# A change to a kernel

A Trainium2 kernel in raw Bass. Each change is traced through the code before it is run; then its result is given, and at the end why.

## The inputs

From the reference program:

~~~python
D_MODEL = 1024
BATCH = 1
SEQ = 256
DEPTH = 4
CHUNK = 64
N_MIXERS = 3
N_LAYERS_A = (DEPTH + 2) // 3
N_LAYERS_B = (DEPTH + 1) // 3
N_LAYERS_C = DEPTH // 3
RMS_EPS = 1e-6
N_MOD = 6
D_FF = -(-8 * D_MODEL // (3 * 256)) * 256
M_D_INNER = 2 * D_MODEL
M_HEAD_DIM = 64
M_HEADS = M_D_INNER // M_HEAD_DIM
M_GROUPS = 8
M_D_STATE = 128
M_D_CONV = 4
M_CONV_DIM = M_D_INNER + 2 * M_GROUPS * M_D_STATE
M_D_IN_PROJ = M_D_INNER + M_CONV_DIM + M_HEADS
R_HEAD_DIM = 64
R_HEADS = D_MODEL // R_HEAD_DIM
R_DECAY_LORA = max(32, int(round(1.8 * D_MODEL ** 0.5 / 32)) * 32)
R_AAA_LORA = max(32, int(round(1.8 * D_MODEL ** 0.5 / 32)) * 32)
R_GATE_LORA = max(32, int(round(0.6 * D_MODEL ** 0.8 / 32)) * 32)
R_GN_EPS = 64e-5
F_HEAD_DIM = 64
F_HEADS = D_MODEL // F_HEAD_DIM
Q_BLOCK = 128
kernel_name = 'hybrid_ssd_rwkv7_fox_adaln_trunk'
~~~

The reference program's inputs, by name, type and shape:

~~~text
x: float32 [1, 256, 1024]
c: float32 [1, 1024]
ada_w: float32 [4, 1024, 6144]
ada_b: float32 [4, 6144]
norm1_w: float32 [4, 1024]
norm2_w: float32 [4, 1024]
ffn_w1: float32 [4, 1024, 2816]
ffn_w3: float32 [4, 1024, 2816]
ffn_w2: float32 [4, 2816, 1024]
m_in_w: float32 [2, 1024, 6176]
m_conv_w: float32 [2, 4, 4096]
m_conv_b: float32 [2, 4096]
m_dt_bias: float32 [2, 32]
m_A_log: float32 [2, 32]
m_D: float32 [2, 32]
m_norm_w: float32 [2, 2048]
m_out_w: float32 [2, 2048, 1024]
r_mix: float32 [1, 6, 1024]
r_w_rkv: float32 [1, 3, 1024, 1024]
r_w0: float32 [1, 1024]
r_w1: float32 [1, 1024, 64]
r_w2: float32 [1, 64, 1024]
r_a0: float32 [1, 1024]
r_a1: float32 [1, 1024, 64]
r_a2: float32 [1, 64, 1024]
r_g1: float32 [1, 1024, 160]
r_g2: float32 [1, 160, 1024]
r_k_k: float32 [1, 1024]
r_k_a: float32 [1, 1024]
r_r_k: float32 [1, 16, 64]
r_lnx_w: float32 [1, 1024]
r_lnx_b: float32 [1, 1024]
r_out_w: float32 [1, 1024, 1024]
f_qkvf_w: float32 [1, 1024, 3088]
f_fgate_b: float32 [1, 16]
f_q_norm_w: float32 [1, 64]
f_k_norm_w: float32 [1, 64]
f_out_w: float32 [1, 1024, 1024]
~~~

## The kernel

This version passes the check below. Parts that the changes do not touch are left out, as marked.

~~~python
from contextlib import ExitStack
import math
import numpy as np
import concourse.bass as bass
from concourse import mybir
ALU = mybir.AluOpType
ACT = mybir.ActivationFunctionType
AX = mybir.AxisListType
F32 = mybir.dt.float32
F32R = mybir.dt.float32r
P = 128
D = 1024
S = 256
DEPTH = 4
KD = D // P
TT = S // P
NB = 512
DFF = 2816
KF = DFF // P
# ... lines 20 to 22 left out
M_G = 8
M_H = 32
HD = 64
R_H = 16
LORA = 64
LORA_G = 160
CH = 64
NC = S // CH
# ... lines 31 to 36 stand in the diff
UNITS = 5
NADA = 24
EARLY = 4
WOVEN = 4
REFILL = (5, 9, 13, 17, 21, 26)
BEFORE_SUMS = max(EARLY + 1, WOVEN + 2)
MIXER_REDUCED = {8: 2, 10: 3, 13: 4}
NEG = -1e30
# ... lines 45 to 69 left out
def trunk(nc, t, out):
    with ExitStack() as ctx:
        def sb(name, shape):
            return ctx.enter_context(nc.sbuf_tensor(name, shape, F32))
        def sem(name):
            return ctx.enter_context(nc.semaphore(name))
# ... lines 76 to 80 left out
        def part(name, off, *shape):
            return nc.alloc_sbuf_tensor_at(name, [P, *shape], F32R, offset=base + 4 * off)
# ... lines 83 to 93 left out
        after = sb("after", [P, P])
# ... lines 95 to 108 left out
        nbias = sb("nbias", [P, M_H])
        rowb = sb("rowb", [P, 208])
        pend = sb("pend", [P, KD, NC])
        w_base = nc.sbuf_base
        assert w_base % 32 == 0
        w_hi = ctx.enter_context(nc.sbuf_tensor("w_hi", [P, UNITS, UNIT], F32R))
        w_lo = ctx.enter_context(nc.sbuf_tensor("w_lo", [P, UNITS, UNIT], F32R))
# ... lines 116 to 122 stand in the diff
        y_hi = part("y_hi", 4096, M_KT, S)
        y_lo = part("y_lo", 0, M_KT, S)
        o_hi = part("o_hi", 6144, KD, S)
        o_lo = part("o_lo", 14592, KD, S)
        ry_hi = part("ry_hi", 18432, KD, S)
        ry_lo = part("ry_lo", 20480, KD, S)
        psum_acc = [ctx.enter_context(nc.psum_tensor(f"psum_acc{i}", [P, NB], F32)) for i in range(4)]
        psum_act = [ctx.enter_context(nc.psum_tensor(f"psum_act{i}", [P, NB], F32)) for i in range(2)]
        psum_dve = [ctx.enter_context(nc.psum_tensor(f"psum_dve{i}", [P, NB], F32)) for i in range(2)]
        def carve(off, *dims):
            n = int(np.prod(dims))
            assert off + n <= ARENA, (off, n)
            v = arena[:, off:off + n]
            if len(dims) == 2:
                v = v.rearrange("p (a b) -> p a b", a=dims[0])
            elif len(dims) == 3:
                v = v.rearrange("p (a b c) -> p a b c", a=dims[0], b=dims[1])
            elif len(dims) == 4:
                v = v.rearrange("p (a b c d) -> p a b c d", a=dims[0], b=dims[1], c=dims[2])
            return v
# ... lines 143 to 149 stand in the diff
        sqz = carve(8192, M_KT, S)
        scT = carve(12288, M_G, 384)
        dec = carve(15360, 3, 384)
        gm = carve(16512, 4, 384)
        m_pieces = part("m_pieces", 18048, TT, 96)
        m_rows = part("m_rows", 18240, S)
        m_narrow = carve(8192, S)[0:M_H, :]
        f_narrow = carve(10240, S)[0:M_H, :]
        zs = carve(15360, 2, NB)
        rsm = carve(16512, 2, S)
        dtv = carve(18560, 5, TT, M_H)
        fqk = carve(0, 2, KD, S)
        fv = carve(4096, TT, D)
        fsq = carve(8192, 2, NB)
        frs = carve(9216, 2, NB)
        flg = carve(10240, 6, 384)
        fpT = carve(12544, 4, 384)
        fst = carve(14080, 4, 2, R_H)
        ffv = carve(14208, 5, TT, R_H)
        f_pieces = part("f_pieces", 16640, TT, 96)
        f_rows = part("f_rows", 16832, S)
        A8 = [carve(2048 * i, KD, S) for i in range(8)]
        r_dx, r_xsA, r_xsB, r_s, r_a, r_r, r_k, r_v = A8
        def unsplit(name, off, *shape):
            return nc.alloc_sbuf_tensor_at(name, [P, *shape], F32, offset=w_base + 4 * off)
        NE = 2 * R_H
        r_before, r_P = (unsplit(nm, 2048 * i, NE, CH) for i, nm in enumerate(("r_before", "r_P")))
        r_upto = carve(2048, NE, CH)
        r_KU = unsplit("r_KU", 4096, NE, 2, CH)
        r_Z = carve(16384, NE, CH)
        r_N, r_Arb, r_X = (carve(18432 + 2048 * i, NE, CH) for i in range(3))
        r_GH = arena[:, 18432:24576].rearrange("p (a e d) -> p e a d", a=3, e=NE)[:, :, 0:3:2, :]
        r_F2 = carve(8192, KD, HD)
        r_key_query = arena[:, 6144:14336].rearrange("p (a x) -> p a x", a=2)
        r_T = {c: carve(24576 + 512 * (c - 1), KD, HD) for c in (1, 2)}
        r_St = {c: carve(6144 + 512 * (c - 1), KD, HD) for c in (1, 2, 3)}
        r_F1 = carve(7680, KD, HD)
        r_hid = carve(18432, 3, S)
        r_vt = hT[:, :, :].rearrange("p a b -> p (a b)").rearrange("p (t d) -> p t d", t=TT)
        r_bt = arena[:, 0:2048].rearrange("p (t d) -> p t d", t=TT)
        r_kt = arena[:, 4096:6144].rearrange("p (t d) -> p t d", t=TT)
        r_xsR, r_xsV = carve(19456, KD, S), carve(21504, KD, S)
        r_gate = carve(16384, KD, S)
        r_hgS = sb("r_hgS", [P, 2, S])
        part_rows = sb("part_rows", [P, S])
        act_full, act_free = sem("act_bank_full"), sem("act_bank_free")
        dve_full, dve_free = sem("dve_bank_full"), sem("dve_bank_free")
        aux_full, aux_free = sem("aux_bank_full"), sem("aux_bank_free")
        woven_full, woven_read = sem("woven_gates_full"), sem("woven_gates_read")
        acc_full, acc_free = sem("acc_full"), sem("acc_free")
        act_step, dve_step, pool_step = sem("act_step"), sem("dve_step"), sem("pool_step")
        landed = [sem(f"slot_landed{i}") for i in range(RING)]
# ... lines 202 to 207 stand in the diff
        consts, vec_landed, x_landed, row_landed = sem("consts"), sem("vectors_landed"), sem("x_landed"), sem("rows_landed")
        first_tap = sem("conv_first_tap")
        masks_ready, nbias_landed = sem("masks_ready"), sem("narrow_bias_landed")
        selectors_ready, pieces_ready = sem("selectors_ready"), sem("sum_pieces_ready")
        c_landed, qkw_landed, d_landed, dskip_ready = sem("c_landed"), sem("qk_norm_landed"), sem("d_skip_landed"), sem("d_skip_ready")
        cond_ready, seventh_ready = sem("cond_ready"), sem("seventh_tile_updated")
        mod_ready = [sem(f"mod_ready{i}") for i in range(2)]
        nsq_ready, rstd_ready, t_ready, h_ready = sem("norm_squares_ready"), sem("rstd_ready"), sem("scaled_ready"), sem("h_ready")
        rows_act, rows_dve = sem("rows_from_act"), sem("rows_from_dve")
        wdt_landed = sem("narrow_weight_landed")
        dt_e, decay_ready = sem("dt_e"), sem("decay_rates_ready")
        xbc_silu, a_ready, gmat_ready = sem("xbc_silu"), sem("log_decay_ready"), sem("gmat_ready")
        z_ready, yz_ready, sq_ready, rs_ready, yn_ready = (sem("z_ready"), sem("yz_ready"), sem("sq_ready"),
                                                          sem("rs_ready"), sem("yn_ready"))
        yn_done = sem("yn_done")
        f_sq, f_rs, f_qk = sem("fox_sq"), sem("fox_rs"), sem("fox_qk_ready")
        f_max, f_exp, f_norm = sem("fox_max"), sem("fox_exp"), sem("fox_norm")
        xs_ready, xk_ready, k_scaled = sem("rwkv_xs_ready"), sem("rwkv_key_input_ready"), sem("rwkv_key_scaled")
        r_v2a, r_a2v = sem("rwkv_dve_to_act"), sem("rwkv_act_to_dve")
        r_v2p, r_a2p, inverse_ready = sem("rwkv_dve_to_pe"), sem("rwkv_act_to_pe"), sem("rwkv_first_inverse_ready")
        out_landed = sem("out_landed")
        r_gated = sem("rwkv_result_gated")
        ry_hi_ready, ry_split = sem("rwkv_y_hi_ready"), sem("rwkv_y_split")
        block = ctx.enter_context(nc.Block())
        loads, key_of = [], {}
        def add(key, *parts):
            key_of[key] = len(loads)
            loads.append(parts)
        def slot(n):
            return ring[:, n % RING, :]
        def rows(w, n0, nn):
            return w[:, n0:n0 + nn].rearrange("(k p) n -> p k n", p=P)
        unit_of, n_units = {}, [0]
        def split(key, *parts):
            add(key, *parts)
            unit_of[key_of[key]] = n_units[0]
            n_units[0] += 2
        def load_ada(l, i):
            m, k = divmod(i, 4)
            add(("ada", l, i), (slice(0, SLOT), t["ada_w"][l][256 * k:256 * k + 256, m * D:(m + 1) * D].rearrange(
                "(k p) n -> p k n", p=P), P, D))
        def load_cols(how, key, w, n0):
# ... lines 250 to 266 stand in the diff
                    load_ada(*pending.pop(0))
        for i in range(8):
            load_ada(0, i)
        for l in range(DEPTH):
            if l % 3 == 0:
                o = l // 3
                for i in range(16):
                    load_cols(split, ("xbc", o, i), t["m_in_w"][o], M_IN + i * 256)
                for i in range(8):
                    load_cols(split, ("z", o, i), t["m_in_w"][o], i * 256)
                    if l == 0:
                        load_ada(0, 8 + i)
                for i in range(8):
                    load_down(split, ("mout", o), t["m_out_w"][o], i)
                    if l == 0 and 3 <= i < 7:
                        load_ada(0, 13 + i)
            elif l % 3 == 1:
                for i in range(2):
                    load_cols(add, ("rkv", 1, i), t["r_w_rkv"][0, 1], i * 256)
                add(("lora",), (slice(0, 512), rows(t["r_w1"][0], 0, LORA), P, LORA),
                    (slice(512, 1024), rows(t["r_a1"][0], 0, LORA), P, LORA),
                    (slice(1024, 2048), t["r_w2"][0], (0, 64), 0),
                    (slice(1024, 2048), t["r_a2"][0], (64, 128), 0))
                add(("g1",), (slice(0, 1280), rows(t["r_g1"][0], 0, LORA_G), P, LORA_G))
                for j, i in [(1, 2), (1, 3)] + [(j, i) for j in (0, 2) for i in range(4)]:
                    load_cols(add, ("rkv", j, i), t["r_w_rkv"][0, j], i * 256)
                add(("g2",), (slice(0, 1024), t["r_g2"][0, 0:128], (0, 128), 0),
                    (slice(1024, 2048), t["r_g2"][0, 128:160], (0, 32), 0))
                for i in range(4):
                    load_down(split, ("rout",), t["r_out_w"][0], i)
            else:
                for i in range(12):
                    load_cols(split, ("qkv", i), t["f_qkvf_w"][0], i * 256)
                for i in range(4):
# ... lines 301 to 312 stand in the diff
            return unit_of[key_of[key]]
        before_rwkv = first_unit("down2", 0, KF // 2 - 1) + 2
        rout0 = first_unit("rout", 0)
        assert rout0 == before_rwkv
        arrive_at, total = [], [0] * RING
        for n, parts in enumerate(loads):
            total[n % RING] += 16 * len(parts)
            arrive_at.append(total[n % RING])
        n_vec_dmas = len(vector_parts()) - 1
        release = {}
        unit_release = []
        mark = {}
# ... lines 325 to 329 left out
        def _(pe):
            jobs = {"act": 0, "dve": 0, "aux": 0}
            def open_bank(who):
                n = jobs[who]
                if n >= 2:
                    pe.wait_ge(act_free if who == "act" else dve_free, n - 1)
                return (psum_act if who == "act" else psum_dve)[n % 2]
# ... lines 337 to 340 left out
            def open_two(who):
# ... lines 342 to 346 left out
                if n:
                    pe.wait_ge(act_free if who == "act" else dve_free, n)
                banks = psum_act if who == "act" else psum_dve
# ... lines 350 to 367 left out
            def read_out(who, n):
                pe.wait_ge(act_free if who == "act" else dve_free, n)
            def all_read_out():
                if jobs["act"]:
                    pe.wait_ge(act_free, jobs["act"])
                if jobs["dve"]:
                    pe.wait_ge(dve_free, jobs["dve"])
            def mm(o, l, r, start=True, stop=True):
                return nc.tensor.matmul(o, l, r, start=start, stop=stop, skip_group_check=True)
            def tr(o, i, n=P):
                return nc.tensor.transpose(o, i, ident[0:n, 0:n])
# ... lines 379 to 387 left out
            count = {"which": 0, "unit": 0, "unit_used": 0, "down": 0}
            def next_unit():
                u = count["unit"]
                count["unit"] += 1
                pe.wait_ge(split_ready, u + 1)
                return w_hi[:, u % UNITS, :], w_lo[:, u % UNITS, :]
            def unit_read(last):
                count["unit_used"] += 1
                last.then_inc(unit_used, 1)
                unit_release.append((unit_used, count["unit_used"]))
            def bank_read(who):
                unit_release.append(({"act": act_full, "dve": dve_full}[who], jobs[who]))
            def down(key, nk, rhs, between, ready=None):
                d = count["down"]
                count["down"] += 1
                if d:
                    pe.wait_ge(acc_free, 4 * d)
# ... lines 405 to 432 left out
            def h_parts(k, r=slice(0, S)):
                need = KD * (count.get("split norms", 0) - 1) + k + 1
                if need > count.get("h waited", 0):
                    pe.wait_ge(h_split, need)
                    count["h waited"] = need
                return h_hi2[count["which"]][:, k, r], h_lo[:, k, r]
            def two_tiles(who):
                b = open_bank(who)
                for u in range(2):
                    w = [v.rearrange("p (k c) -> p k c", k=KD) for v in next_unit()]
                    for k in range(KD):
                        last = mm3(b[:, u * S:(u + 1) * S], (w[0][:, k, :], w[1][:, k, :]), h_parts(k), k == 0, k == KD - 1)
                    if u == 0:
                        unit_read(last)
                close_bank(who, last)
                bank_read(who)
            def h_high(k):
                need = KD * (count["split norms"] - 1) + k + 1
                pe.wait_ge(h_hi_ready, need)
                return h_hi2[count["which"]][:, k, :]
            def first_tiles(who, narrow=False, more=None):
                bn = None
                if narrow and who == "act":
                    if jobs["act"]:
                        pe.wait_ge(act_free, jobs["act"])
                    bn, b = psum_act[jobs["act"] % 2], psum_act[(jobs["act"] + 1) % 2]
                else:
                    if narrow:
                        bn = open_bank("act")
                    b, b2 = open_bank(who), open_bank(more) if more else None
                w = [[v.rearrange("p (k c) -> p k c", k=KD) for v in next_unit()] for u in range(2)]
                for k in range(KD):
                    h = h_high(k)
                    if narrow:
                        mm(bn[0:M_H, 0:S], wn_hi[:, k, :], h, k == 0, False)
                        mm(bn[0:M_H, 0:S], wn_lo[:, k, :], h, False, False)
                    for u in range(2):
                        o = b[:, u * S:(u + 1) * S]
                        mm(o, w[u][0][:, k, :], h, k == 0 and u == 0, False)
                        mm(o, w[u][1][:, k, :], h, False, False)
                if more:
                    w.append([v.rearrange("p (k c) -> p k c", k=KD) for v in next_unit()])
                    for k in range(KD):
                        mm(b2[:, 0:S], w[2][0][:, k, :], h_high(k), k == 0, False)
                        mm(b2[:, 0:S], w[2][1][:, k, :], h_high(k), False, False)
                for k in range(KD):
                    low = h_parts(k)[1]
                    if narrow:
                        last = mm(bn[0:M_H, 0:S], wn_hi[:, k, :], low, False, k == KD - 1)
                        if k == KD - 1:
                            close_bank("act", last)
                    for u in range(2):
                        last = mm(b[:, u * S:(u + 1) * S], w[u][0][:, k, :], low, False, k == KD - 1)
                        if k == KD - 1 and u == 0:
                            unit_read(last)
                close_bank(who, last)
                bank_read(who)
                if more:
                    for k in range(KD):
                        last = mm(b2[:, 0:S], w[2][0][:, k, :], h_parts(k)[1], False, k == KD - 1)
                    unit_read(last)
                    w = [v.rearrange("p (k c) -> p k c", k=KD) for v in next_unit()]
                    for k in range(KD):
                        last = mm3(b2[:, S:2 * S], (w[0][:, k, :], w[1][:, k, :]), h_parts(k), k == 0, k == KD - 1)
                    close_bank(more, last)
                    bank_read(more)
# ... lines 499 to 550 left out
            def norm(l, which):
                bank = []
                def pair(j):
                    if not bank:
                        bank.append(open_bank("act"))
                    if j == 3 and count["down"]:
                        pe.wait_ge(acc_free, 4 * count["down"] - 3)
# ... lines 558 to 566 left out
                    if count["down"]:
                        keep_busy(5 if which else 8 if l == 1 else 2)
                    norms[0] += 1
                    count["which"] = which
                    if (l, which) == (1, 0):
                        all_read_out()
                    else:
                        count["split norms"] = count.get("split norms", 0) + 1
                return pair
            def x_out(j):
                pe.wait_ge(acc_free, 8 * DEPTH - 4 + j + 1)
                who = ("act", "dve")[j % 2]
                b = open_bank(who)
                for tt in range(TT):
# ... lines 581 to 596 stand in the diff
            def mamba(o):
                pe.wait_ge(wn_split, 1 if o == 0 else 3)
                note(("conv", o))
                for i in range(16):
                    two_tiles("dve") if i else first_tiles("dve", narrow=True)
                    if i == 1:
                        narrow(m_narrow, jobs["act"], M_H)
                note(("xT", o))
                if count["down"]:
                    pe.wait_ge(acc_free, 4 * count["down"])
                place = {"step": 0}
                def weave(steps):
                    for at in range(place["step"], place["step"] + steps):
                        g, u, k = at // (2 * KD), at // KD % 2, at % KD
                        if k == 0:
                            place["w"] = [v.rearrange("p (k c) -> p k c", k=KD) for v in next_unit()]
                        w_h, w_l = place["w"]
                        last = mm3(psum_acc[g][:, u * S:(u + 1) * S], (w_h[:, k, :], w_l[:, k, :]), h_parts(k), k == 0, k == KD - 1)
                        if k == KD - 1 and u == 0:
                            unit_read(last)
                        elif k == KD - 1:
                            last.then_inc(woven_full, 1)
                            unit_release.append((woven_full, WOVEN * o + g + 1))
# ... lines 620 to 687 left out
            def fox():
# ... lines 689 to 730 left out
                pe.wait_ge(acc_free, 4 * count["down"])
# ... lines 732 to 777 left out
            def rwkv():
# ... lines 779 to 860 left out
                def gram(who, pair, lh, rh):
                    b, last = open_two(who), [None, None]
                    for e in range(8):
                        k, tt = 4 * pair + e // 2, e % 2
# ... lines 865 to 878 left out
                def both(pair, lh):
                    n = jobs["aux"]
                    pe.wait_ge(aux_free, n)
                    for e in range(8):
                        k, tt = 4 * pair + e // 2, e % 2
# ... lines 884 to 894 left out
                pe.wait_ge(acc_free, 4 * count["down"])
# ... lines 896 to 962 left out
                def chunk_round(banks, chunks, *terms):
                    last = [None, None]
                    for k in range(KD):
                        for n, (lh, rh) in enumerate(terms):
                            for s, c in enumerate(chunks):
                                tt, pr = c // 2, half(c % 2)
# ... lines 969 to 1038 left out
                down(("rout",), KD, lambda k: (ry_hi[:, k, :], ry_lo[:, k, :]), norm(1, 1), lambda k: pe.wait_ge(ry_split, k // 2 + 1))
# ... lines 1040 to 1074 left out
        def _(dve):
# ... lines 1076 to 1078 left out
            def tell(ins, s=dve_step, hold=True):
                counts[s.name] = counts.get(s.name, 0) + 1
                ins.then_inc(s, 1)
                if hold:
                    dve.wait_ge(s, counts[s.name])
            def take():
                dve.wait_ge(dve_full, job[0] + 1)
                return psum_dve[job[0] % 2]
            def give(ins):
                job[0] += 1
                ins.then_inc(dve_free, 1)
                dve.wait_ge(dve_free, job[0])
# ... lines 1091 to 1098 left out
            def flat(v):
                return v.rearrange("p a b -> p (a b)")
# ... lines 1101 to 1104 left out
            def adaln(l, i):
# ... lines 1106 to 1108 left out
                for k in range(2):
                    for hf in range(2):
# ... lines 1111 to 1113 left out
                        raw, scale = slot(n)[:, k * D + hf * NB:k * D + (hf + 1) * NB], col("c", 2 * k4 + k)
                        if k4 == 0 and k == 0:
                            ins = V.tensor_scalar(o, raw, scale, None, ALU.mult)
                        else:
                            ins = V.scalar_tensor_tensor(out=o, in0=raw, scalar=scale, in1=o, op0=ALU.mult, op1=ALU.add)
                        if k == 1 and hf == 1:
                            tell(ins, ada_used, hold=False)
# ... lines 1121 to 1127 left out
            def stream(until):
                if not rwkv_done[0]:
                    until = min(until, before_rwkv)
                while at["load"] < len(loads):
                    n = at["load"]
                    if n in unit_of:
                        while at["unit"] < unit_of[n] + 2:
                            u = at["unit"]
                            if u >= until:
                                return
                            dve.wait_ge(hi_ready, u + 1)
                            raw = unit_view(n, u - unit_of[n])
# ... lines 1140 to 1146 stand in the diff
                    elif keys[n][0] == "ada":
                        if u_next(n) >= until:
                            return
                        adaln(*keys[n][1:])
                    at["load"] += 1
            def next_part():
                while at["load"] not in unit_of and keys[at["load"]][0] != "ada":
# ... lines 1154 to 1157 left out
            def u_next(n):
                while n < len(loads) and n not in unit_of:
# ... lines 1160 to 1193 left out
            def norm(l, which):
# ... lines 1195 to 1198 left out
                def low(k):
                    dve.wait_ge(h_hi_ready, KD * split_norms[0] + k + 1)
                    tell(V.scalar_tensor_tensor(out=h_lo[:, k, :], in0=hT[:, k, :], scalar=mcol[:, 16 * which + k:16 * which + k + 1],
                                                in1=h_hi2[which][:, k, :].bitcast(F32), op0=ALU.add, op1=ALU.subtract), h_split, hold=False)
                for k in range(KD):
                    tell(V.scalar_tensor_tensor(out=hT[:, k, :], in0=x[:, k, :], scalar=nsc[:, which, k:k + 1], in1=rstd[:, :],
                                                op0=ALU.mult, op1=ALU.mult), t_ready, hold=False)
                if splits:
                    for k in range(KD):
                        low(k)
                    split_norms[0] += 1
            def split_narrow(i, width):
                dve.wait_ge(wdt_landed, 16 * i)
                tell(V.tensor_copy(wn_hi[:, :, 0:width], wnar[:, :, 0:width]))
                tell(V.tensor_tensor(wn_lo[:, :, 0:width], wnar[:, :, 0:width], wn_hi[:, :, 0:width].bitcast(F32), ALU.subtract), wn_split)
            res = [0]
            def residual(g, units):
                for j in range(4):
# ... lines 1217 to 1219 left out
                    for u in range(2):
                        k = 2 * j + u
                        tell(V.scalar_tensor_tensor(out=x[:, k, :], in0=psum_acc[j][:, u * S:(u + 1) * S], scalar=gate[:, g, k:k + 1],
                                                    in1=x[:, k, :], op0=ALU.mult, op1=ALU.add),
                             acc_free if u else seventh_ready if j == 3 else dve_step, hold=False)
                res[0] += 1
            def ffn(l):
                f0 = first_unit("up", l, 0, 0)
                def low(i):
# ... lines 1229 to 1243 stand in the diff
                    stream(first_unit("down2", l, 0) + k + 1 + UNITS)
                    reduced_part(*part)
                stream(first_unit("down2", l, 0) + KF + UNITS - 3)
                residual(1, first_unit("down2", l, 0) + KF + UNITS - 2)
            def mamba(o):
                f0 = first_unit("xbc", o, 0)
                stream(f0 + UNITS)
# ... lines 1251 to 1254 left out
                for j in range(16):
                    stream(f0 + 2 * j + UNITS)
# ... lines 1257 to 1296 left out
                for h in range(M_H):
                    if h >= 4 and h % 2 == 0:
                        pair_out((h - 4) // 2)
                    dve.wait_ge(act_free, a0 + h + 1)
# ... lines 1301 to 1305 left out
                def gated(g):
                    stream(f0 + 32 + 2 * g + UNITS)
                    if g < WOVEN:
                        dve.wait_ge(woven_read, WOVEN * o + g + 1)
                    else:
                        dve.wait_ge(act_free, mark[("zdone", o, g)][0])
                    tell(V.tensor_tensor(flat(xbcT[:, 2 * g:2 * g + 2, :]), flat(xbcT[:, 2 * g:2 * g + 2, :]), zs[:, g % 2, :], ALU.mult), yz_ready)
# ... lines 1313 to 1337 left out
            def fox():
                f0 = first_unit("qkv", 0)
# ... lines 1340 to 1385 left out
            def rwkv():
# ... lines 1387 to 1418 left out
                dve.wait_ge(act_free, m0 + 11)
# ... lines 1420 to 1516 left out
                for c in range(1, NC):
                    b = take()
                    cs = slice(c * CH, (c + 1) * CH)
                    dve.wait_ge(act_free, mark["chunks"][0] + 4 + c + 1)
# ... lines 1521 to 1527 left out
                def low(j):
                    v = slice(2 * j, 2 * j + 2)
                    dve.wait_ge(ry_hi_ready, j + 1)
                    tell(V.tensor_tensor(flat(ry_lo[:, v, :]), flat(r_k[:, v, :]), flat(ry_hi[:, v, :]).bitcast(F32), ALU.subtract), ry_split, hold=False)
                for j in range(4):
# ... lines 1533 to 1539 left out
                    dve.wait_ge(act_free, mark["gate", j])
# ... lines 1541 to 1575 left out
        def _(act):
# ... lines 1577 to 1579 left out
            def tell(ins, s=act_step, hold=True):
                counts[s.name] = counts.get(s.name, 0) + 1
                ins.then_inc(s, 1)
                if hold:
                    act.wait_ge(s, counts[s.name])
            def take():
                act.wait_ge(act_full, job[0] + 1)
                return psum_act[job[0] % 2]
            def give(ins):
                job[0] += 1
                ins.then_inc(act_free, 1)
                act.wait_ge(act_free, job[0])
            def flat(v):
                return v.rearrange("p a b -> p (a b)")
# ... lines 1594 to 1598 left out
            def stream(until):
                if not rwkv_done[0]:
                    until = min(until, before_rwkv)
                while at[0] < min(until, n_units[0]):
                    u = at[0]
                    n = split_loads[u // 2]
                    if u % 2 == 0:
                        act.wait_ge(landed[n % RING], arrive_at[n])
                    if u >= UNITS:
                        act.wait_ge(*unit_release[u - UNITS])
# ... lines 1609 to 1615 stand in the diff
            def log_exp_table():
                nc.scalar.preload_act_table_set("natural_log_exp_and_others")
            def norm(l, which):
                for j in range(3):
                    if norms[0]:
                        act.wait_ge(acc_free, 4 * norms[0] - 3 + j)
                    tell(A(flat(nsq[:, 2 * j:2 * j + 2, :]), flat(x[:, 2 * j:2 * j + 2, :]), ACT.Square), nsq_ready, hold=False)
                if norms[0]:
                    act.wait_ge(seventh_ready, norms[0])
                tell(A(nsq[:, 6, :], x[:, 6, :], ACT.Square), nsq_ready, hold=False)
                if norms[0]:
                    act.wait_ge(acc_free, 4 * norms[0])
                tell(A(nsq[:, 7, :], x[:, 7, :], ACT.Square), nsq_ready, hold=False)
# ... lines 1629 to 1633 left out
                act.wait_ge(mod_ready[which], l + 1)
                for k in range(KD):
                    act.wait_ge(t_ready, KD * norms[0] + k + 1)
                    shift = mcol[:, 16 * which + k:16 * which + k + 1]
                    if (l, which) == (1, 0):
                        tell(A(hT[:, k, :], hT[:, k, :], ACT.Identity, bias=shift), h_ready, hold=False)
                    else:
                        tell(A(h_hi2[which][:, k, :], hT[:, k, :], ACT.Identity, bias=shift), h_hi_ready, hold=False)
# ... lines 1642 to 1661 stand in the diff
                stream(first_unit("down2", l, 0) + KF + UNITS - 2)
            def rows_out():
                b = take()
                give(A(part_rows[:, :], b[:, 0:S], ACT.Copy))
            def log1p_exp(v, heads):
                b = take()
                give(A(v[:, 0], b[:, 0:TT * heads].rearrange("p (t h) -> p t h", t=TT), ACT.Copy))
# ... lines 1669 to 1671 left out
            def mamba(o):
                f0 = first_unit("xbc", o, 0)
                stream(f0 + UNITS)
# ... lines 1675 to 1683 left out
                d0 = mark[("conv", o)][1]
# ... lines 1685 to 1693 left out
                def silu(j):
                    act.wait_ge(dve_free, bank_of(j) + 1)
                    v = flat(xbcT[:, 2 * j:2 * j + 2, :])
                    tell(A(v, v, ACT.Silu), xbc_silu)
# ... lines 1698 to 1724 left out
                def gated(g):
                    stream(f0 + 32 + 2 * g + UNITS)
                    if g == 0:
                        act.wait_ge(gmat_ready, M_H * (o + 1))
                    if g >= 2:
                        act.wait_ge(yz_ready, M_G * o + g - 1)
                    if g < WOVEN:
                        act.wait_ge(woven_full, WOVEN * o + g + 1)
                        tell(A(zs[:, g % 2, :], psum_acc[g][:, :], ACT.Silu), woven_read)
                    else:
                        b = take()
                        give(A(zs[:, g % 2, :], b[:, :], ACT.Silu))
# ... lines 1737 to 1766 left out
            def fox():
                f0 = first_unit("qkv", 0)
# ... lines 1769 to 1776 left out
                def inv_rms(i):
                    act.wait_ge(dve_free, mark["fox"][1] + i + 1 + (i >= 5))
# ... lines 1779 to 1809 left out
            def rwkv():
# ... lines 1811 to 1834 left out
                for j in range(4):
                    act.wait_ge(k_scaled, j + 1)
                    if j == 0:
                        act.wait_ge(dve_free, mark["kproj"][1] + 4)
# ... lines 1839 to 1841 left out
                for j in range(4):
                    act.wait_ge(dve_free, mark["ksum"][1] + j + 1)
# ... lines 1844 to 1891 left out
                act.wait_ge(dve_full, mark["solved"])
# ... lines 1893 to 1905 left out
                for j in range(4):
                    act.wait_ge(dve_free, mark["gn"][1] + j + 1)
# ... lines 1908 to 1966 left out
        def _(pool):
# ... lines 1968 to 2017 left out
            for l in range(1, DEPTH):
                pool.wait_ge(acc_free, 8 * l - 4)
# ... lines 2020 to 2043 left out
def kernel(**inputs):
# ... lines 2045 to 2055 left out
    for i, (shape, dtype) in enumerate(_OUTS):
        dt = _mybir.dt.from_np(_np.dtype(dtype))
        outs.append(nc.dram_tensor(f"out_{i}_dram", shape, dt, kind="ExternalOutput").ap())
# ... lines 2059 to 2061 left out
~~~

## The check

Each version is built for the chip and then run in the instruction-level simulator with its race detector on. The run must end, and the outputs must be finite and agree with the reference within bounds. A version can fail by a data race, a semaphore race, a deadlock, NaN or inf, wrong values, a read of memory that it has not written, or a refusal by the build. The simulator fills memory that was never written with NaN and refuses most reads of bytes that still belong to an earlier tile.

## Change 1, to the kernel above

~~~diff
--- before.py
+++ after.py
@@ -31,6 +31,7 @@
 EPS = 1e-6
 R_GN_EPS = 64e-5
 E_HALF = math.exp(-0.5)
+UP = -(-KF // 4)
 UNIT = 1024
 SLOT = 2 * UNIT
 RING = 4
@@ -116,7 +117,7 @@
         assert nc.sbuf_base == w_base + 4 * 2 * UNITS * UNIT
         wn_hi = ctx.enter_context(nc.sbuf_tensor("wn_hi", [P, KD, M_H], F32R))
         wn_lo = ctx.enter_context(nc.sbuf_tensor("wn_lo", [P, KD, M_H], F32R))
-        h_hi2 = (part("h_hi_mixer", 18880, KD, S), part("h_hi_ffn", 14848, KD, S))
+        h_hi2 = (part("h_hi_mixer", 18880, KD, S), part("h_hi_ffn", 15360, KD, S))
         h_lo = part("h_lo", ARENA, KD, S)
         g_hi = part("g_hi", 2048, KF, S)
         g_lo = part("g_lo", 7680, KF, S)
@@ -143,7 +144,7 @@
         vrow = carve(8192, NVT, P)
         nsq = carve(0, KD, S)
         x_rows = carve(2048, TT, D)
-        gx = carve(13312, 3, NB)
+        gx = carve(13312, 4, NB)
         ada = carve(ARENA - 6144, 6, D)
         xbcT = carve(0, 32, S)
         xd = carve(8192, TT, M_IN)
@@ -202,6 +203,8 @@
         ada_used, unit_used = sem("ada_slot_used"), sem("unit_used")
         hi_ready, split_ready = sem("unit_hi_ready"), sem("unit_split_ready")
         h_hi_ready, h_split, g_hi_ready, g_split = sem("h_hi_ready"), sem("h_split"), sem("g_hi_ready"), sem("g_split")
+        up_full, up_silu, up_gated = sem("up_sums_full"), sem("up_silu_written"), sem("up_gated")
+        g_turned = sem("gated_turned")
         ident_ready = sem("identity_ready")
         wn_split = sem("narrow_weight_split")
         vcol_ready = sem("vectors_ready")
@@ -250,17 +253,22 @@
             how(key, (slice(0, SLOT), rows(w, n0, 256), P, 256))
         def load_down(how, key, w, i):
             how((*key, i), (slice(0, SLOT), w[256 * i:256 * i + 256, :].rearrange("(k p) n -> p k n", p=P), P, D))
+        def load_up(l, j, i):
+            width = min(NB, DFF - NB * j)
+            deep = UNIT // width
+            split(("up", l, j, i), *((slice(m * UNIT, (m + 1) * UNIT), rows(t[w][l][deep * P * i:deep * P * (i + 1), :], NB * j, width), P, width)
+                                     for m, w in enumerate(("ffn_w1", "ffn_w3"))))
         def ffn_parts(l):
             return [(l, 5)] + ([(l + 1, m) for m in (2, 3, 4, 0, 1)] if l + 1 < DEPTH else [])
         def ffn_reduced(l):
             return [(k, part) for k, part in zip((2, 4, 6, 8, 11, 16), ffn_parts(l)) if part[1] != 2]
         def load_ffn(l):
             pending = [(pl, 4 * m + k) for pl, m in ffn_parts(l) for k in range(4)]
-            for i in range(KF // 2):
-                for m, w in enumerate(("ffn_w1", "ffn_w3")):
-                    load_cols(split, ("up", l, i, m), t[w][l], i * 256)
-                    if pending and i and not (m and i % 4 == 3):
-                        load_ada(*pending.pop(0))
+            for n in range(KF):
+                j, i = divmod(n, 4)
+                load_up(l, j, i)
+                if pending and n > 1 and n % 8 != 7:
+                    load_ada(*pending.pop(0))
             for i in range(KF // 2):
                 load_down(split, ("down2", l), t["ffn_w2"][l], i)
                 if pending:
@@ -301,12 +309,20 @@
                     load_down(split, ("fout",), t["f_out_w"][0], i)
             load_ffn(l)
         def unit_view(n, u):
+            if len(loads[n]) == 2:
+                return slot(n).rearrange("p (m c) -> p m c", m=2)[:, :, u * NB:(u + 1) * NB]
             if loads[n][0][3] == 256:
                 return slot(n).rearrange("p (k c) -> p k c", k=KD)[:, :, u * P:(u + 1) * P]
             return slot(n)[:, u * UNIT:(u + 1) * UNIT]
         ada_order = [key[1:] for key in key_of if key[0] == "ada"]
         ada_place = {key: i for i, key in enumerate(ada_order)}
         assert all(ada_place[l, 4 * m + 3] == ada_place[l, 4 * m] + 3 for l in range(DEPTH) for m in range(6))
+        def group_end(f0, j):
+            return f0 + min(KD * (j + 1), 2 * KF)
+        def turned_bank(i):
+            j, q = divmod(i, 2)
+            banks = psum_acc if j % 2 == 0 else [*psum_act, *psum_dve]
+            return banks[q + (2 if j == UP - 1 else 0)]
         def part_sum(l, m):
             return ada[:, m, :]
         def first_unit(*key):
@@ -581,16 +597,80 @@
                     for u in range(2):
                         last = tr(b[:, (2 * tt + u) * P:(2 * tt + u + 1) * P], x[:, 2 * j + u, tt * P:(tt + 1) * P])
                 close_bank(who, last)
+            def up_banks(j):
+                return psum_acc if j % 2 == 0 else [*psum_act, *psum_dve]
+            def up_moving(w, j, c):
+                if j < KF // 4:
+                    return [w[:, m * NB:(m + 1) * NB] for m in range(2)]
+                return [w.rearrange("p (m c n) -> p m c n", m=2, c=2)[:, :, c, :]]
+            def up_high(j, k, w, c):
+                for tt in range(TT):
+                    h = h_high(k)[:, tt * P:(tt + 1) * P]
+                    banks = up_banks(j)[2 * tt:2 * tt + 2]
+                    for part in w:
+                        for b, moving in zip(banks, up_moving(part, j, c)):
+                            mm(b[:, :], h, moving, k == 0 and part is w[0], False)
+            def up_low(j, k, w, c):
+                for tt in range(TT):
+                    h = h_parts(k, slice(tt * P, (tt + 1) * P))[1]
+                    banks = up_banks(j)[2 * tt:2 * tt + 2]
+                    for b, moving in zip(banks, up_moving(w[0], j, c)):
+                        last = mm(b[:, :], h, moving, False, False)
+                return last
+            def up_unit(l, j, k, w, c):
+                for tt in range(TT):
+                    h = h_parts(k, slice(tt * P, (tt + 1) * P))
+                    banks = up_banks(j)[2 * tt:2 * tt + 2]
+                    for n, (lh, part) in enumerate(((h[0], w[0]), (h[0], w[1]), (h[1], w[0]))):
+                        for b, moving in zip(banks, up_moving(part, j, c)):
+                            last = mm(b[:, :], lh, moving, k == 0 and n == 0, k == KD - 1 and n == 2)
+                    if k == KD - 1 and tt == 0:
+                        last.then_inc(up_full, 1)
+                return last
+            def turn_gated(l, j):
+                for q in range(min(2, KF // 2 - 2 * j)):
+                    pe.wait_ge(up_gated, 2 * UP * l + 2 * j + 2)
+                    b = up_banks(j)[q + (2 if j == UP - 1 else 0)]
+                    for f in (2 * q, 2 * q + 1):
+                        for tt in range(TT):
+                            last = tr(b[:, (f % 2 * TT + tt) * P:(f % 2 * TT + tt + 1) * P], gx[:, (2 * j + tt) % 4, f * P:(f + 1) * P])
+                    last.then_inc(g_turned, 1)
             def ffn(l):
                 note(("ffn", l))
-                for i in range(KF // 2):
-                    if i == 0:
-                        first_tiles("act", more="dve")
-                    else:
-                        two_tiles("act")
-                        two_tiles("dve")
+                pe.wait_ge(acc_free, 4 * count["down"])
+                for j in range(UP):
+                    if j == 1:
+                        all_read_out()
+                    if j >= 2:
+                        pe.wait_ge(g_split, KF // 2 * l + 2 * j - 2)
+                    deep = 1 if j < KF // 4 else 2
+                    held = []
+                    for k in range(KD):
+                        if k % deep == 0:
+                            w = next_unit()
+                        if j == 0 and k < 5:
+                            up_high(j, k, w, 0)
+                            held.append((k, w))
+                            if k >= 2:
+                                unit_read(up_low(j, *held.pop(0), 0))
+                            continue
+                        while held:
+                            unit_read(up_low(j, *held.pop(0), 0))
+                        last = up_unit(l, j, k, w, k % deep)
+                        if k == KD - 1:
+                            last.then_inc(up_full, 1)
+                            unit_release.append((up_full, 2 * UP * l + 2 * j + 2))
+                        elif k % deep == deep - 1:
+                            unit_read(last)
+                        if j and k == 3:
+                            turn_gated(l, j - 1)
                 reduced = dict(ffn_reduced(l))
+                pe.wait_ge(g_split, KF // 2 * l + 2 * (UP - 1))
                 def ready(k):
+                    if k == 1:
+                        turn_gated(l, UP - 1)
+                    if k == 4:
+                        pe.wait_ge(g_split, KF // 2 * (l + 1))
                     reduced_at(k, reduced)
                     pe.wait_ge(g_split, KF // 2 * l + k // 2 + 1)
                 down(("down2", l), KF, lambda k: (g_hi[:, k, :], g_lo[:, k, :]), norm(l + 1, 0) if l + 1 < DEPTH else x_out, ready)
@@ -1140,7 +1220,7 @@
                             o = w_lo[:, u % UNITS, :]
                             hi = w_hi[:, u % UNITS, :].bitcast(F32)
                             if len(raw.shape) == 3:
-                                o, hi = (v.rearrange("p (k c) -> p k c", k=KD) for v in (o, hi))
+                                o, hi = (v.rearrange("p (k c) -> p k c", k=raw.shape[1]) for v in (o, hi))
                             tell(V.tensor_tensor(o, raw, hi, ALU.subtract), split_ready, hold=False)
                             at["unit"] += 1
                         release[n] = (split_ready, unit_of[n] + 2)
@@ -1229,15 +1309,25 @@
                     v = slice(2 * i, 2 * i + 2)
                     dve.wait_ge(g_hi_ready, KF // 2 * l + i + 1)
                     tell(V.tensor_tensor(flat(g_lo[:, v, :]), gx[:, i % 3, :], flat(g_hi[:, v, :]).bitcast(F32), ALU.subtract), g_split, hold=False)
-                stream(f0 + UNITS)
-                for i in range(KF // 2):
-                    stream(f0 + 4 * i + 2 + UNITS)
-                    b = take()
-                    dve.wait_ge(act_free, mark[("ffn", l)][0] + i + 1)
-                    give(V.tensor_tensor(gx[:, i % 3, :], gx[:, i % 3, :], b[:, :], ALU.mult))
-                    if i:
-                        low(i - 1)
-                low(KF // 2 - 1)
+                def gated(j):
+                    for tt in range(TT):
+                        n = 2 * j + tt
+                        banks = psum_acc if j % 2 == 0 else [*psum_act, *psum_dve]
+                        b = banks[2 * tt + 1][:, :] if j < KF // 4 else banks[2 * tt][:, 256:512]
+                        v = gx[:, n % 4, 0:b.shape[1]]
+                        dve.wait_ge(up_silu, 2 * UP * l + n + 1)
+                        tell(V.tensor_tensor(v, v, b, ALU.mult), up_gated)
+                def low(i):
+                    v = slice(2 * i, 2 * i + 2)
+                    b = turned_bank(i)
+                    dve.wait_ge(g_hi_ready, KF // 2 * l + i + 1)
+                    tell(V.tensor_tensor(flat(g_lo[:, v, :]), b[:, :], flat(g_hi[:, v, :]).bitcast(F32), ALU.subtract), g_split, hold=False)
+                for j in range(UP):
+                    stream(group_end(f0, j) - 1 + UNITS)
+                    gated(j)
+                    stream(group_end(f0, j) + (3 if j < UP - 2 else 1) + UNITS)
+                    for i in range(2 * j, min(2 * j + 2, KF // 2)):
+                        low(i)
                 if l in (1, 2):
                     split_narrow(l + 1, R_H if l == 1 else M_H)
                 for k, part in ffn_reduced(l):
@@ -1609,7 +1699,7 @@
                     o = w_hi[:, u % UNITS, :]
                     raw = unit_view(n, u % 2)
                     if len(raw.shape) == 3:
-                        o = o.rearrange("p (k c) -> p k c", k=KD)
+                        o = o.rearrange("p (k c) -> p k c", k=raw.shape[1])
                     tell(A(o, raw, ACT.Copy), hi_ready)
                     at[0] += 1
             norms = [0]
@@ -1642,20 +1732,26 @@
                 norms[0] += 1
             def ffn(l):
                 f0 = first_unit("up", l, 0, 0)
+                def silu(j):
+                    for tt in range(TT):
+                        n = 2 * j + tt
+                        banks = psum_acc if j % 2 == 0 else [*psum_act, *psum_dve]
+                        b = banks[2 * tt][:, :] if j < KF // 4 else banks[2 * tt][:, 0:256]
+                        act.wait_ge(up_full, 2 * UP * l + n + 1)
+                        if n >= 4:
+                            act.wait_ge(g_turned, KF // 2 * l + 2 * (j - 1))
+                        tell(A(gx[:, n % 4, 0:b.shape[1]], b, ACT.Silu), up_silu)
                 def high(i):
-                    act.wait_ge(dve_free, mark[("ffn", l)][1] + i + 1)
-                    tell(A(flat(g_hi[:, 2 * i:2 * i + 2, :]), gx[:, i % 3, :], ACT.Copy), g_hi_ready)
-                for i in range(KF // 2):
-                    stream(f0 + 4 * i + UNITS)
-                    b = take()
-                    if i >= 3:
-                        act.wait_ge(g_split, KF // 2 * l + i - 2)
-                    give(A(gx[:, i % 3, :], b[:, :], ACT.Silu))
-                    stream(f0 + 4 * i + 2 + UNITS)
-                    if i:
-                        high(i - 1)
-                log_exp_table()
-                high(KF // 2 - 1)
+                    act.wait_ge(g_turned, KF // 2 * l + i + 1)
+                    tell(A(flat(g_hi[:, 2 * i:2 * i + 2, :]), turned_bank(i)[:, :], ACT.Copy), g_hi_ready)
+                for j in range(UP):
+                    stream(group_end(f0, j) - 1 + UNITS)
+                    silu(j)
+                    if j == UP - 1:
+                        log_exp_table()
+                    stream(group_end(f0, j) + (3 if j < UP - 2 else 1) + UNITS)
+                    for i in range(2 * j, min(2 * j + 2, KF // 2)):
+                        high(i)
                 for k, part in ffn_reduced(l):
                     stream(first_unit("down2", l, 0) + k + UNITS - 1)
                     rows_out()
~~~

### Trace

1. Hunks in order.
- `UP = -(-KF // 4)` = 6.
- `h_hi_ffn` moves from float 14848 to 15360 (ends 17408). `gx` grows to 4×512 (13312..15360).
- New semaphores `up_full, up_silu, up_gated, g_turned`.
- `load_up`: w1 and w3 blocks in one slot; `unit_view` gains a two-part case; `group_end` and `turned_bank` are added.
- PE: up-projection with tokens on partitions, in `psum_acc` (even j) or `[*psum_act, *psum_dve]` (odd j), then PE transposes.
- DVE and ACT: unit rearrange uses `raw.shape[1]`; `ffn` is rewritten, with `low` redefined.

2. Arena. `g_hi` is 2048..7680, `g_lo` 7680..13312, `gx` 13312..15360, `h_hi_ffn` 15360..17408, `h_hi_mixer` from 18880. These are disjoint. Does the added tail 16896..17408 hit a live buffer? `rsm`, `f_rows`, `gm`, `r_gate` and `r_Z` lie there. All are mixer buffers consumed before the mixer's down projection ends, while ACT writes `h_hi_ffn` only after `t_ready`, which follows the residual. `zs` (15360..16384) was overlapped by the old placement too, and its last use, `gated`, feeds `yz_ready` before mout ends. Closed.

3. Loads. For n = 0..19, j = n//4, width 512, deep = 2: each part is 2 k-tiles × 512 = 1024 floats. For n = 20, 21, j = 5, width 2816−2560 = 256, deep = 4. Total 22 loads, 44 units = `2 * KF`. `unit_view` gives `[P, 2, 512]`: for j<5 unit u is k-tile u; for j=5 it holds two k-tiles of 256. The destination rearrange has k=2, c=512. Other split loads have one part, so they keep their old path; `g2` and `lora` go through `add`. Arrival counts use `16 * len(parts)`. Ada loads during up: n = 2..21 without 7 and 15, 18; old loop: 20 − 2 = 18. Same.

4. Matmul shapes. Stationary is h [128, 128 tokens]; moving is [128, 512], one full bank. For j=5 `up_moving` gives `[:, :, c, :]`, [P, 2, 256], so w1 lands in columns 0..255 and w3 in 256..511 of `banks[2 * tt]`, as `silu` and `gated` read them. Partitions stay in dim 0 and the element count is 512, within the limits the Trainium skill gives for the moving operand and a bank. Whether the builder objects to a 3-D moving operand against a 2-D output is not shown.

5. Accumulation. Each bank gets one start, at k=0 with `part is w[0]`, covering all 512 columns. In j=0, k=0..4 run the high terms and the low terms follow two later; at k=5 the held 3 and 4 are drained. Every low term comes after its bank's start, and no other start enters that bank. Contraction is complete.

6. Unit releases. j=0 releases 0,1,2 at k=2,3,4, then 3,4 at k=5, then 5, 6, and unit 7 through `up_full`. The list stays in unit order, one entry each. j=5: `unit_read` at k=1,3,5, `up_full` at k=7. PE needs at most five units unreleased at k=4, equal to `UNITS`; it needs six only after release 0. No stall.

7. Stream against PE progress. j=0: `stream(f0 + 12)` reaches unit 11 and needs release 6 only, given by PE at k=6 without ACT's `silu`. After `silu(0)`, `stream(f0 + 16)` needs releases up to unit 10, k=2 of group 1, before the `turn_gated(0)` at k=3. PE's k=3 needs unit 11, already split before `gated(0)`. Middle, j=3: group 4 starts after `g_split` ≥ 11l+6, groups 0..2, finished by earlier iterations. j=4: until 46 needs release 40, given at k=1 of group 5. j=5: until 48 needs release 42, at k=5; then until 50 needs release 44, the first down unit.

8. Does release 44 precede `turn_gated(l, 5)` in `ready(1)`? Down k=0 needs unit 44, split in the until-48 stream, and `g_split` 11l+10, already reached. If the omitted `down` body marks unit k read before calling `ready(k + 1)`, it does. Those lines are left out; the surviving ACT line `k + UNITS - 1` is one unit more cautious. This is a residual question, not a printed fault.

9. Ring. ACT waiting for a load needs DVE to have released the load four back. In the up loop DVE runs the same `until` values in the same places, and handles ada loads with `u_next(n) < until`. At `gated(j)` DVE needs `silu(j)`, after which ACT enters the next stream and DVE follows. No cycle.

10. `gx` reuse. n=4 (j=2, slot 0) waits `g_turned` ≥ 11l+2, both transposes of group 0. n=10 (j=5) waits 11l+8, groups 0..3, so slot 2, last used by group 3, is free. Turns per layer are 5×2+1 = 11 = `KF // 2`; silu and gated counts are 12 = `2 * UP`. Thresholds agree across layers.

11. PSUM ownership. Could a transpose overwrite an unread product? `turn_gated` waits `up_gated` 12l+2j+2, both token halves, and `gated` follows `up_silu`, so ACT and DVE have finished with all four banks. Within a group the tt=0 banks are read while PE writes the tt=1 banks, which differ. `gated` on the shared j=5 bank waits for that half's silu. `low(i)` waits `g_hi_ready`, so ACT and DVE do not read one turned bank together. Reuse by j+2 waits `g_split` through group j.

12. Entry and exit. j=0 waits `acc_free` 4·down; j=1 calls `all_read_out`. Takes and gives vanish with their opens on both sides, so job numbers match. Before down, `g_split` 11l+10 frees `psum_acc`. The last group turns into `psum_dve[0]`; `psum_act` is free after `turn_gated` at k=1, before the reduction at k=2. From k=4 `g_split` 11(l+1) frees the dve bank. Whether the k=2 reduction opens a dve bank before that lies in omitted lines.

13. Layout. Column `(f % 2 * TT + tt) * P`, i = 2j+q, k-tile 4j+f = 2i+f%2: matches `g_hi[:, 2i:2i+2, :]`. The transposes here accumulate nothing. `low` has one PSUM input, one SBUF input; `gated` likewise. The old `low` with `i % 3` is shadowed by the second definition before any call.

14. Weighing. No printed line yields a fault. The riskiest access is the last group's transpose into `psum_dve[0]`, closed by the `up_gated` wait and the k=4 `g_split` wait; the unseen `down` order (step 8) and reduction banks leave some risk of deadlock or a bank race. The forecast is a pass.

Verdict before the run: it passes the check (chance of passing: 77 in 100).

### Result

The version passed the check. It also gave the right result on a Trainium2 chip.

## Why change 1 passed

A near version failed with a data race:

~~~text
PsumBankConflict: PSUM bank conflict (core 0): Activation READ(psum_acc0) and the earlier PE WRITE(psum_acc0) both use PSUM bank 0, partitions 0-31, and nothing orders them: the earlier instruction is PE instruction #2508 and engine Activation is only synchronized with PE instructions through #2490.
Prior Instruction I-2932 :  PE Matmult out=[dt.float32@psum_acc0_set+256:[[512, 128], [1, 256]]] in=[dt.float32r@g_hi_52_set:[[5632, 128], [1, 256]], dt.float32r@w_lo_set+3200:[[5120, 128], [1, 128]]] start_tensor_calc=False stop_tensor_calc=False tile_size=(128, 128) tile_position=(0, 0) 
[cut]
~~~

From that version to this one:

~~~diff
--- before.py
+++ after.py
@@ -666,4 +666,5 @@
                             turn_gated(l, j - 1)
                 reduced = dict(ffn_reduced(l))
+                pe.wait_ge(g_split, KF // 2 * l + 2 * (UP - 1))
                 def ready(k):
                     if k == 1:
@@ -1325,5 +1326,5 @@
                     stream(group_end(f0, j) - 1 + UNITS)
                     gated(j)
-                    stream(group_end(f0, j) + (3 if j < UP - 1 else 1) + UNITS)
+                    stream(group_end(f0, j) + (3 if j < UP - 2 else 1) + UNITS)
                     for i in range(2 * j, min(2 * j + 2, KF // 2)):
                         low(i)
@@ -1749,5 +1750,5 @@
                     if j == UP - 1:
                         log_exp_table()
-                    stream(group_end(f0, j) + (3 if j < UP - 1 else 1) + UNITS)
+                    stream(group_end(f0, j) + (3 if j < UP - 2 else 1) + UNITS)
                     for i in range(2 * j, min(2 * j + 2, KF // 2)):
                         high(i)
~~~

The weak place is the hand-over of `psum_acc` from the up-projection to the down projection. `turned_bank(8)` and `turned_bank(9)` (j=4, even) are `psum_acc[0]` and `psum_acc[1]`. ACT `high` and DVE `low` read them there, while `down` accumulates into `psum_acc` from its first matmul.

Nothing else on PE covers those reads. `acc_free` counts residual reads only, and `ready(0)` asks just for `g_split` 11l+1. The line before `down`, `pe.wait_ge(g_split, KF // 2 * l + 2 * (UP - 1))`, asks for 11l+10. DVE reaches that after `low(9)`, and each `low` follows its `high` through `g_hi_ready`, so both readers are done.

The near version lacks that wait. Its message names a PE matmul of `g_hi` and `w_lo` into `psum_acc0`, a down-projection write, against an unordered ACT read of `psum_acc0`; likely `high(8)`, as the reader is not printed. The deciding rule, that two engines must not touch one bank and quadrant unordered, is in the message and agrees with the Trainium skill's PSUM page.

The other differing lines move j=4's second stream bound from 48 to 46, so `high(8)` waits on release 40 rather than 42. They bring the reads forward without ordering them. The wait alone, with bound 48, was not run.

The trace in hindsight. The forecast was right. Step 12 decided it: "Before down, `g_split` 11l+10 frees `psum_acc`" is the line the near version lacked. Step 14 names the `psum_dve[0]` transpose as riskiest instead; that access is also ordered.

Step 6 is false in "PE needs at most five units unreleased at k=4": units 0 and 1 are released at k=2 and k=3, so only 2, 3 and 4 are held, and three is the most at any k.

Step 8 is false in "split in the until-48 stream": the until-46 stream at j=4 already splits units 44 and 45, and the until-48 stream adds only 46 and 47. Unit 44 is thus ready earlier than step 8 says, so its conclusion is not harmed.

Step 8 (order inside `down`), step 9 (ring releases) and step 12's k=2 reduction bank rested on left-out lines. Step 4 left the 3-D moving operand open. The pass settles these for the build and the simulator, and the chip run gave the right result.

To carry over. When transposed results are put back into PSUM banks that the next phase accumulates into, check that the writer waits for the last group's readers on every engine, and not only for the first tile it consumes.
